# A change to a kernel

A Trainium2 kernel in Tile. Each change is traced through the code before it is run; then its result is given, and at the end why.

## The inputs

From the reference program:

~~~python
D_MODEL = 1024
BATCH = 1
SEQ = 512
DEPTH = 2
GRID_W = 64
CTX_LEN = 256
HEAD_DIM = 64
H_ATT = 6
H_KV = 2
H_RET = 4
H_SSD = 6
SSD_GROUPS = 2
SSD_STATE = 128
SSD_CONV = 5
D_ATT = H_ATT * HEAD_DIM
D_KV = H_KV * HEAD_DIM
D_RET = H_RET * HEAD_DIM
D_SSD = H_SSD * HEAD_DIM
D_XBC = D_SSD + 2 * SSD_GROUPS * SSD_STATE
D_MIX = D_ATT + D_RET + D_SSD
D_FF = 4 * D_MODEL
IN_SPLITS = (D_ATT, D_KV, D_KV, D_RET, D_RET, D_RET, D_RET, D_SSD, D_XBC, 2 * H_SSD)
D_IN = sum(IN_SPLITS)
Q_BLOCK = 128
CHUNK = 128
ROPE_THETA = 10000.0
EPS = 1e-6
F32 = jnp.float32
kernel_name = 'hybrid_parallel_heads_dit_block'
_first_inputs = setup_inputs
_narrow_inputs = setup_inputs
~~~

The reference program's inputs, by name, type and shape:

~~~text
x: float32 [1, 512, 1024]
c: float32 [1, 1024]
ctx: float32 [1, 256, 1024]
c_ctx: float32 [1024]
w_mod: float32 [2, 1024, 6144]
b_mod: float32 [2, 6144]
norm_g: float32 [2, 4, 1024]
w_in: float32 [2, 1024, 2956]
w_out: float32 [2, 1024, 1024]
q_norm_g: float32 [2, 64]
k_norm_g: float32 [2, 64]
ret_decay_logit: float32 [2, 2, 4]
ret_gn_g: float32 [2, 256]
ret_gn_b: float32 [2, 256]
ssd_conv_w: float32 [2, 5, 896]
ssd_conv_b: float32 [2, 896]
ssd_dt_bias: float32 [2, 2, 6]
ssd_a_log: float32 [2, 2, 6]
ssd_d: float32 [2, 6]
ssd_norm_g: float32 [2, 384]
w_ff1: float32 [2, 1024, 4096]
w_ff2: float32 [2, 4096, 1024]
~~~

## The kernel

This version passes the check below. Parts that the changes do not touch are left out, as marked.

~~~python
from contextlib import ExitStack
import numpy as np
import concourse.bass as bass
import concourse.tile as tile
from concourse import mybir
from concourse._compat import with_exitstack
F32 = mybir.dt.float32
F32R = mybir.dt.float32r
F16 = mybir.dt.float16
I32 = mybir.dt.int32
BF16 = mybir.dt.bfloat16
AF = mybir.ActivationFunctionType
ALU = mybir.AluOpType
AX = mybir.AxisListType
PSUM = bass.MemoryType.PSUM
DRAM = bass.MemoryType.DRAM
D = 1024
SEQ = 512
CTX = 256
TOK = SEQ + CTX
DEPTH = 2
KC = D // 128
FF = 4 * D
GRID_W = 64
THETA = 10000.0
EPS = 1e-6
C_ID, C_TU, C_TL, C_COS, C_SIN, C_END = 0, 128, 256, 384, 640, 896
REL = 256
QA, KA, VA, QR, KR, VR, GR, Z0, XBC, DT0 = 0, 384, 512, 640, 896, 1152, 1408, 1664, 2048, 2944
R_B, R_G, R_CW, R_CB, R_SG, R_END = 0, 48, 80, 115, 122, 125
P_QG, P_KG, P_DTB, P_AL, P_RD, P_SD, P_END = 0, 64, 128, 140, 152, 160, 166
# ... lines 32 to 52 left out
def bc(ap, axis, n):
    a = ap.unsqueeze(axis)
    shape = list(a.shape)
    shape[axis] = n
    return a.broadcast_to(shape)
def run(gen, n=99):
    for _ in range(n):
        if next(gen, 0) == 0:
            break
# ... lines 62 to 91 left out
):
    nc = tc.nc
    V, S, G, T = nc.vector, nc.scalar, nc.gpsimd, nc.tensor
    def dump(name, ap):
        if dbg is not None and name in dbg:
            nc.sync.dma_start(dbg[name], ap)
    cp = ctx.enter_context(tc.tile_pool(name="cp", bufs=1))
    sm = ctx.enter_context(tc.tile_pool(name="sm", bufs=2))
    wp = ctx.enter_context(tc.tile_pool(name="wp", bufs=1))
    pp = ctx.enter_context(tc.tile_pool(name="pp", bufs=2, space=PSUM))
    dp = ctx.enter_context(tc.tile_pool(name="dp", bufs=1, space=DRAM))
    def pA(shape, name):
        return pp.tile(shape, F32, tag="pa", name=name)
    def pB(shape, name):
        return pp.tile(shape, F32, tag="pb", name=name)
    def pC(shape, name):
        return pp.tile(shape, F32, tag="pc", name=name)
    ident = cp.tile([128, 128], F32, name="ident")
    nc.sync.dma_start(ident, cst_d[:, C_ID : C_ID + 128])
    sel = cp.tile([128, 4], F32, name="sel")
# ... lines 112 to 115 left out
    for n in (2, 4):
        grp[n] = cp.tile([128, n], F32, name=f"grp{n}")
# ... lines 118 to 120 left out
    epsc = cp.tile([128, 1], F32, name="epsc")
    G.memset(epsc, EPS)
    onehot = cp.tile([128, 12], F32R, name="onehot")
    V.tensor_tensor(onehot, ident[:, 0:12], ident[:, 32:44], ALU.add)
    def transpose(o, i):
        T.transpose(o, i, ident[: i.shape[0], : i.shape[0]])
    def rsqrt(y, xin, n, use):
        h = sm.tile([128, n], F32, tag=f"rh_{use}", name="rq_h", bufs=2 if use in ("x", "qk") else 1)
        t = sm.tile([128, n], F32, tag=f"rt_{use}", name="rq_t", bufs=2 if use in ("x", "qk") else 1)
        i = t.bitcast(I32)
        V.tensor_single_scalar(i, xin.bitcast(I32), 1, ALU.arith_shift_right)
        V.tensor_scalar(y.bitcast(I32), i, -1.0, float(0x5F3759DF), ALU.mult, ALU.add)
        V.tensor_scalar(h, xin, -0.5, None, ALU.mult)
        for _ in range(3):
            if n == 1:
                V.scalar_tensor_tensor(t, y, h, y, ALU.mult, ALU.mult)
            else:
                V.tensor_tensor(t, y, y, ALU.mult)
                V.tensor_tensor(t, t, h, ALU.mult)
            V.scalar_tensor_tensor(y, t, 1.5, y, ALU.add, ALU.mult)
    def rsqrt_mean(y, ssum, use, D=D, n=1):
        h = sm.tile([128, n], F32, tag=f"mh_{use}", name="rm_h", bufs=3 if n == 1 else 1)
        t = sm.tile([128, n], F32, tag=f"mt_{use}", name="rm_t", bufs=3 if n == 1 else 1)
        S.activation(t, ssum, AF.Sqrt, scale=1.0 / D, bias=epsc)
        V.tensor_scalar(h, ssum, -0.5 / D, -0.5 * EPS, ALU.mult, ALU.add)
        V.reciprocal(y, t)
        if n == 1:
            V.scalar_tensor_tensor(t, y, h, y, ALU.mult, ALU.mult)
        else:
            V.tensor_tensor(t, y, y, ALU.mult)
            V.tensor_tensor(t, t, h, ALU.mult)
        V.scalar_tensor_tensor(y, t, 1.5, y, ALU.add, ALU.mult)
    def softplus(y, xin, n):
        e = sm.tile([128, n], F32, tag="sp_e", name="sp_e", bufs=1)
        s = sm.tile([128, n], F32, tag="sp_s", name="sp_s", bufs=1)
        q = sm.tile([128, n], F32, tag="sp_q", name="sp_q", bufs=1)
# ... lines 157 to 168 left out
    def wraw(src, shape, name):
        r = wp.tile([128, 1024], F32, tag="wr", name=f"wr_{name}", bufs=3)
        v = r[:, : shape[1] * shape[2]].rearrange("p (a b) -> p a b", a=shape[1])
        for s_ap, c0, n0 in src:
            nc.sync.dma_start(v[:, :, c0 : c0 + n0], s_ap)
        return v
    def wunit(src, shape, name, lo_eng=None, pool=None):
        h = (pool or wp).tile([128, 2144 if pool is None else 2048], F32R, tag="wh", name=f"wh_{name}", bufs=2 if name[:2] == "o1" and pool else 1 if pool else 3)
        l = (pool or wp).tile([128, 2144 if pool is None else 2048], F32R, tag="wl", name=f"wl_{name}", bufs=2 if name[:2] == "o1" and pool else 1 if pool else 3)
# ... lines 178 to 187 left out
    def wcols(w, k0, cols):
        return lambda a0, an: [(krows(w, k0 + a0, an, c, n), o, n) for c, o, n in cols]
    def krows(w, k0, kn, c0, cn):
        return w[k0 * 128 : (k0 + kn) * 128, c0 : c0 + cn].rearrange("(k p) n -> p k n", p=128)
    crow = sm.tile([R_END, 128], F32, tag="prow", name="crow", bufs=1)[0:16]
# ... lines 193 to 196 left out
    craw = sm.tile([128, 16], F32, tag="craw", name="craw")
    cth = sm.tile([128, 16], F32, tag="cth", name="cth")
    S.activation(craw, cps, AF.Copy, scale=0.5)
    S.activation(cth, craw, AF.Tanh)
    csil = cp.tile([128, KC, 2], F32, name="csil")
    V.scalar_tensor_tensor(csil.rearrange("p k v -> p v k"), cth.rearrange("p (v k) -> p v k", v=2), 1.0,
                           craw.rearrange("p (v k) -> p v k", v=2), ALU.add, ALU.mult)
    chl = cp.tile([128, KC, 4], F32R, name="chl")
    V.tensor_copy(chl[:, :, 0:4:2], csil)
    V.tensor_tensor(chl[:, :, 1:4:2], csil, chl[:, :, 0:4:2].bitcast(F32), ALU.subtract)
    grow = [dp.tile([2, 2, D], F32, name=f"grow{l}") for l in range(DEPTH)]
    pcol = [cp.tile([128, R_END], F32, name=f"pcol{l}") for l in range(DEPTH)]
    abc = [cp.tile([128, 4, KC, 2], F32, name=f"abc{l}") for l in range(DEPTH)]
    def load_pcol(l):
        r = sm.tile([R_END, 128], F32, tag="prow", name=f"prow{l}", bufs=1)
# ... lines 212 to 224 left out
    def mod_cols(l, sec, q, nrow):
# ... lines 226 to 233 left out
        t = sm.tile([128, 2, 4], F32, tag="mc_t", name=f"mc{l}_{sec}")
# ... lines 235 to 239 left out
        else:
            u = sm.tile([128, 4, 4], F32, tag="mc_u", name=f"mu{l}_{sec}")
# ... lines 242 to 251 left out
        else:
# ... lines 253 to 255 left out
            r = sm.tile([R_END, 128], F32, tag="prow", name=f"grow{l}_{sec}", bufs=1)[:8]
# ... lines 257 to 260 left out
    def mod_exact(l, sec, raw, row):
        q = pB([2, 512], f"mq{l}_{sec}")
        for k in range(KC):
            v = raw(f"m{l}_{sec}_{k}")
            nc.sync.dma_start(v, w_mod[l, k * 128 : (k + 1) * 128, sec * 512 : (sec + 1) * 512])
            T.matmul(q, csil[:, k, :], v, start=k == 0, stop=k == KC - 1)
            yield
        r = row([2, 512], f"mr{l}_{sec}")
        S.activation(r, q, AF.Copy)
        mod_cols(l, sec, r, 2)
    def mod_whole(l, sec, row):
        q = pB([2, 512], f"mq{l}_{sec}")
        for u in range(4):
            r = wraw(wcols(w_mod[l], 0, [(sec * 512, 0, 512)])(2 * u, 2), (128, 2, 512), f"m{l}_{sec}_{u}")
            for k in range(2):
                T.matmul(q, csil[:, 2 * u + k, :], r[:, k], start=u + k == 0, stop=u + k == 4)
            if u == 3:
                r = row([2, 512], f"mr{l}_{sec}")
                S.activation(r, q, AF.Copy)
            yield
        mod_cols(l, sec, r, 2)
# ... lines 282 to 318 left out
    def cond_cols(n):
        m = 128 // n
        K = D // m
        r = sm.tile([R_END, 128], F32, tag="prow", name="crow_g", bufs=1)
# ... lines 323 to 327 left out
        a = sm.tile([128, 2 * K], F32, tag=f"cg_a{n}", name="cg_a", bufs=1)
        t = sm.tile([128, 2 * K], F32, tag="cg_t", name="cg_t", bufs=1)
        S.activation(a, q, AF.Copy, scale=0.5)
# ... lines 331 to 333 left out
    def mod_groups(secs, acc, cs):
        n = len(secs)
        m = 128 // n
        for k in range(D // m):
            if k % 2 == 0:
                r2 = wp.tile([128, 1024], F32, tag="wr", name=f"wr_mg{secs[0][0]}_{secs[0][1]}_{k}", bufs=3).rearrange(
# ... lines 340 to 355 left out
        r = sm.tile([128, 2, 4, n], F32, tag="mg_r", name=f"mg{secs[0][0]}_{secs[0][1]}", bufs=1)
# ... lines 357 to 360 left out
    def gate_row(pool, l, which, stream):
        g = pool.tile([128, D], F32, tag="gate", name=f"gr{l}{which}{stream}")
        nc.sync.dma_start(g, grow[l][which, stream].partition_broadcast(128))
        return g
    def norm_stat(src, junk, root=True):
        ss = sm.tile([128, 1], F32, tag="nss", name="nss", bufs=3)
        rs = sm.tile([128, 1], F32, tag="nrs", name="nrs", bufs=3)
        S.activation(junk, src, AF.Square, accum_out=ss)
        if root:
            rsqrt_mean(rs, ss, "n")
            return rs
        V.tensor_scalar(ss, ss, 1.0 / D, EPS, ALU.mult, ALU.add)
        rsqrt(rs, ss, 1, "x")
        return rs
    def modulate(q, xv, tt, l, which, hT, lo_eng=None, ks=(0, KC), cut=KC // 2):
        st = 0 if tt < 4 else 1
        for k in range(*ks):
            A = abc[l][:, 2 * which, k, st : st + 1]
            B = abc[l][:, 2 * which + 1, k, st : st + 1]
# ... lines 380 to 387 left out
    def norm_tile(src, xh, tt, l, which, hT, lo_eng=None, half_bank=None):
        rs = norm_stat(src, xh)
        S.activation(xh, src, AF.Copy, scale=rs)
        if half_bank:
            q = [half_bank([128, 4, 128], f"nps{j}") for j in range(2)]
            q = [q[k // 4][:, k % 4, :] for k in range(KC)]
        else:
            q = pA([128, KC, 128], "nps")
            q = [q[:, k, :] for k in range(KC)]
        for k in range(KC):
            transpose(q[k], xh[:, k * 128 : (k + 1) * 128])
        modulate(q, xh.rearrange("p (k t) -> p k t", k=KC), tt, l, which, hT, lo_eng)
    def mm3(o, a, b, first, last):
        T.matmul(o, a[0], b[0], start=first, stop=False)
        T.matmul(o, a[0], b[1], start=False, stop=False)
        T.matmul(o, a[1], b[0], start=False, stop=last)
    xmid = [dp.tile([TOK, D], F32, name=f"xmid{l}") for l in range(DEPTH)]
    xend = dp.tile([TOK, D], F32, name="xend")
    def rows(ap, tt):
        return ap[tt * 128 : (tt + 1) * 128, :]
    def x_in(l, tt):
        if l == 0:
            return rows(x[0], tt) if tt < 4 else rows(xctx[0], tt - 4)
        return rows(xend, tt)
    def tiles(pool, name, n=6):
        return (pool.tile([128, n, KC, 128], F32R, tag="bigh", name=f"{name}_h"),
                pool.tile([128, n, KC, 128], F32R, tag="bigl", name=f"{name}_l"))
    def big(pool, name, ntok=TOK):
        return (pool.tile([128, KC, ntok], F32R, tag="bigh", name=f"{name}_h"),
                pool.tile([128, KC, ntok], F32R, tag="bigl", name=f"{name}_l"))
    def kv_unit(l):
        return wunit(wcols(w_in[l], 0, [(KA, 0, 256), (DT0, 256, 12)]), (128, 8, 268), f"kv{l}")
    def xbc_unit(l, js, eng=None):
        n = 128 * len(js)
        return wunit(wcols(w_in[l], 0, [(XBC + js[0] * 128, 0, n)]), (128, 8, n), f"xbc{l}{js[0]}", eng)
    def mixers(l, mp, hT, alloc_mix, kvw=None):
        wc = l < DEPTH - 1
        NQ = 6 if wc else 4
        NT = NQ * 128
        t3 = lambda shape, name, dt=F32: mp.tile(shape, dt, tag="t3", name=f"{name}{l}", bufs=4)
        u3 = lambda shape, name, dt=F32: mp.tile(shape, dt, tag="u3", name=f"{name}{l}", bufs=6)
        n9 = lambda shape, name, dt=F32: mp.tile(shape, dt, tag="n9", name=f"{name}{l}", bufs=2)
        m6 = lambda shape, name, dt=F32: mp.tile(shape, dt, tag="m6", name=f"{name}{l}", bufs=3)
        s1 = lambda shape, name, dt=F32: mp.tile(shape, dt, tag="s1", name=f"{name}{l}", bufs=3)
        par = pars[l]
        cst = mp.tile([128, C_END - C_TU], F32, tag="cst", name=f"cst{l}")
# ... lines 434 to 438 left out
        rel = mp.tile([128, REL], F32, tag="rel", name=f"rel{l}")
        nc.sync.dma_start(rel, rel_d)
        qad = dp.tile([TOK, 384], F32, name=f"qad{l}")
        kad = dp.tile([TOK, 128], F32, name=f"kad{l}")
        vad = dp.tile([TOK, 128], F32, name=f"vad{l}")
        qrd = dp.tile([TOK, 256], F32, name=f"qrd{l}")
        krd = dp.tile([TOK, 256], F32, name=f"krd{l}")
        vrd = dp.tile([TOK, 256], F32, name=f"vrd{l}")
        sgd = dp.tile([TOK, 256], F32, name=f"sgd{l}")
        szd = dp.tile([TOK, 384], F32, name=f"szd{l}")
        ssdd = dp.tile([TOK, 384], F32, name=f"ssdd{l}")
        attd = dp.tile([384, TOK], F32, name=f"attd{l}")
        tv = lambda d, n=6: d[0 : n * 128].rearrange("(t p) c -> p t c", p=128)
        v3 = lambda ap: ap.rearrange("p (h d) -> p h d", d=64)
        v4 = lambda ap: ap.rearrange("p (h x d) -> p h x d", x=2, d=32)
        hh, hl = hT
        def tm_group(name, n, cols, nt, consume, banks=(pB,), us=None):
            us = us or [wunit(wcols(w_in[l], 4 * u, cols), (128, 4, n), f"{name}{l}{u}", G if name == "qa" else None) for u in range(2)]
            for tt in range(nt):
                q = banks[tt % len(banks)]([128, 512], f"{name}p{l}{tt}")
                for k in range(KC):
                    u, i = divmod(k, KC // len(us))
                    mm3(q[:, :n], (hh[:, tt, k, :], hl[:, tt, k, :]), (us[u][0][:, i, :], us[u][1][:, i, :]), k == 0, k == KC - 1)
                consume(tt, q)
                yield
        def stage(n, name):
            return mp.tile([128, 512], F32, tag="st", name=f"st_{name}{l}", bufs=3)[:, :n]
        def rope(st, t, nh):
            t2 = s1([128, 384], "rp")[:, : nh * 64]
            sv = sinv[:, t].rearrange("p (x d) -> p x d", x=2)
            G.tensor_tensor(v4(t2)[:, :, :, 0:16], v4(st)[:, :, :, 16:32], bc(sv[:, :, 0:16], 1, nh), ALU.mult)
            G.tensor_tensor(v4(t2)[:, :, :, 16:32], v4(st)[:, :, :, 0:16], bc(sv[:, :, 16:32], 1, nh), ALU.mult)
            G.tensor_tensor(v3(st), v3(st), bc(cosv[:, t], 1, nh), ALU.mult)
            G.tensor_tensor(st, st, t2, ALU.add)
        def qk_norm(q, st, t, nh, goff, ms=None):
            n = nh * 64
            late = ms is not None
            if not late:
                ms = sm.tile([128, 8], F32, tag="qk_m", name="qk_m")[:, :nh]
                rs = sm.tile([128, 8], F32, tag="qk_r", name="qk_r")[:, :nh]
# ... lines 479 to 489 left out
        dtr = cp.tile([128, 6, 12], F32, tag="dtr", name=f"dtr{l}")
        kvr = {}
        kvt = m6([128, 6, 256], "kvt")
        def c_kv(t, q):
            if t % 3 == 0 and l == 0:
                kvr[t // 3] = kvt[:, t : t + 3, :]
            elif t % 3 == 0:
                kvr[t // 3] = wp.tile([128, D], F32, tag="wr", name=f"kvr{l}{t}", bufs=3)[:, 0:768].rearrange(
                    "p (t c) -> p t c", t=3)
            S.activation(kvr[t // 3][:, t % 3, :], q[:, 0:256], AF.Copy)
            V.tensor_tensor(dtr[:, t, :], q[:, 256:268], par[:, P_DTB : P_DTB + 12], ALU.add)
# ... lines 501 to 505 left out
        def kv_post():
            for i in range(2):
# ... lines 508 to 511 left out
                ms = sm.tile([128, 3, 2], F32, tag="km", name=f"km{l}{i}")
                rs = sm.tile([128, 3, 2], F32, tag="kr", name=f"kr{l}{i}")
# ... lines 514 to 524 left out
        def mod_secs(*secs):
            if l == 0:
                for s in secs:
                    yield from (mod_whole if s in (6,7,8,9,) else mod_split)(0, s, lambda shape, name: mp.tile([128, 512], F32, tag="fcol", name=name)[: shape[0]])
        def chain(*gens):
            for g in gens:
                yield from g
        mods_gen = mod_secs(*range(4, 10))
        dtv = mp.tile([128, 6, 12], F32, tag="dtv", name=f"dtv{l}")
        la = mp.tile([128, 6, 12], F32, tag="la", name=f"la{l}")
        fcol = mp.tile([128, 512], F32, tag="fcol", name=f"fcol{l}")[:, :384].rearrange("p (t c) -> p t c", t=6)
        wst = mp.tile([128, 6, 12], F32, tag="wst", name=f"wst{l}")
        dec = mp.tile([128, 6, 12], F32, tag="dec", name=f"dec{l}")
        expf = mp.tile([128, 6, 12], F32, tag="expf", name=f"expf{l}")
        ncol = mp.tile([128, 6, 12], F32, tag="ncol", name=f"ncol{l}")
        frow = u3([128, TOK], "frow", F32R)
        def decays():
            softplus(dtv.rearrange("p a b -> p (a b)"), dtr.rearrange("p a b -> p (a b)"), 72)
            ea = sm.tile([128, 12], F32, tag="ea", name=f"ea{l}")
# ... lines 544 to 567 left out
        BT, CT = {}, {}
# ... lines 569 to 608 left out
        for js in ((3, 4), (5, 6), (0, 1), (2,)):
            h, lo = kvw[1] if js[0] == 3 and len(kvw) > 1 else xbc_unit(l, js)
            for i, j in enumerate(js):
# ... lines 612 to 615 left out
                if j == 5:
                    decays()
        y_tok = n9([128, 6, 384], "y_tok")
        gfb = {}
        def ssd_mask(g):
            q = pA([128, 6, 128], f"G{l}{g}")
            for t in range(NQ):
                T.matmul(q[:, t, :], BT[g][:, tcol(t) : tcol(t) + 128], CT[g][:, tcol(t) : tcol(t) + 128], start=True, stop=True)
            gfb[g] = m6([128, 2, 6, 128], f"gfb{g}")
            V.tensor_tensor(gfb[g][:, 0, :NQ], q[:, :NQ], bc(triu, 1, NQ), ALU.mult)
            V.tensor_tensor(gfb[g][:, 1, :NQ], q[:, :NQ], gfb[g][:, 0, :NQ], ALU.subtract)
        mats = {}
        def ssd_head_a(h):
            g = h // 3
            gf = gfb[g]
            a = t3([128, 6, 128], f"a{h}")
            for d in range(2):
                r = 6 * d + h
                qf = pA([128, 6, 128], f"F{l}{h}{d}")
                qv = qf.rearrange("p a b -> p (a b)")
                oh = onehot[:, r : r + 1].broadcast_to([128, 128])
                T.matmul(qv[:, 0:512], oh, frow[:, 0:512], start=True, stop=True)
                if wc:
                    T.matmul(qv[:, 512:768], oh, frow[:, 512:768], start=True, stop=True)
                for t in range(NQ):
                    if d == 0:
                        S.activation(a[:, t, :], qf[:, t, :], AF.Identity, bias=ncol[:, t, r : r + 1])
                    else:
                        V.scalar_tensor_tensor(a[:, t, :], qf[:, t, :], ncol[:, t, r : r + 1], a[:, t, :], ALU.add, ALU.min)
            S.activation(a[:, :NQ], a[:, :NQ], AF.Exp)
            tb = t3([128, 6, 128], f"tb{h}")
            G.tensor_tensor(tb[:, :NQ], gf[:, 1, :NQ], bc(dtv[:, :NQ, 6 + h], 2, 128), ALU.mult)
            for t in range(NQ):
                V.scalar_tensor_tensor(tb[:, t, :], gf[:, 0, t, :], dtv[:, t, h : h + 1], tb[:, t, :], ALU.mult, ALU.add)
            G.tensor_tensor(tb[:, :NQ], tb[:, :NQ], a[:, :NQ], ALU.mult)
            mats[h] = tb
        def ssd_head_b(h):
            o = 64 * (h % 2)
            xc = slice((h // 2) * 128, (h // 2 + 1) * 128)
            for t0, t1 in ((0, 4), (4, 6))[: 2 if wc else 1]:
                q = pC([128, t1 - t0, 128], f"yi{l}{h}{t0}")
                for t in range(t0, t1):
                    T.matmul(q[:, t - t0, :], mats[h][:, t, :], xs_tok[:, t, xc], start=True, stop=True)
                yv = y_tok[:, t0:t1, h * 64 : (h + 1) * 64]
                V.tensor_tensor(yv, yv, q[:, :, o : o + 64], ALU.add)
        sst = [mp.tile([128, 6, 64], F32, tag=f"S{d}", name=f"S{l}{d}") for d in range(2)]
        orders = ([4, 5, 0, 1, 2, 3], [5, 4, 3, 2, 1, 0])
        def ssd_state(i):
            for d in range(2):
# ... lines 665 to 668 left out
                if i < 5:
                    vw = s1([128, 6, 64], "vw")
                    V.tensor_tensor(vw, v3(xs_tok[:, t]), bc(wst[:, t, hs], 2, 64), ALU.mult)
                if i > 0 and (wc or t < 4):
                    q = pC([128, 6, 64], f"in{l}{d}{i}")
                    for g in range(2):
                        T.matmul(f2(q[:, 3 * g : 3 * g + 3, :]), CT[g][:, tcol(t) : tcol(t) + 128],
                                 f2(st[:, 3 * g : 3 * g + 3, :]), start=True, stop=True)
                    yv = v3(y_tok[:, t])
                    for h in range(6):
                        V.scalar_tensor_tensor(yv[:, h, :], q[:, h, :], expf[:, t, 6 * d + h : 6 * d + h + 1], yv[:, h, :],
                                               ALU.mult, ALU.add)
                if i < 5:
                    q = pC([128, 6, 64], f"ds{l}{d}{i}")
                    for g in range(2):
                        T.matmul(f2(q[:, 3 * g : 3 * g + 3, :]), b_tok[:, t, g * 128 : (g + 1) * 128],
# ... lines 685 to 691 left out
        qss = mp.tile([128, 6, 6], F32, tag="qss", name=f"qss{l}")
        qrs = mp.tile([128, 6, 6], F32, tag="qrs", name=f"qrs{l}")
        G.memset(qss, 1.0)
        def c_qa(t, q):
            st = stage(384, f"qa{t}")
            qk_norm(q[:, 0:384], st, t, 6, P_QG, qss[:, t, :])
            nc.sync.dma_start(tv(qad)[:, t, :], st)
        def c_krv(t, q):
            st = stage(512, f"krv{t}")
            S.activation(st, q, AF.Copy)
            if t < 4:
                rope(st[:, 0:256], t, 4)
            nc.sync.dma_start(tv(krd)[:, t, :], st[:, 0:256])
            nc.sync.dma_start(tv(vrd)[:, t, :], st[:, 256:512])
        def c_qg(t, q):
            st = stage(512, f"qg{t}")
            th = s1([128, 384], f"th{t}")[:, 0:256]
            S.activation(st[:, 0:256], q[:, 0:256], AF.Copy)
            S.activation(th, q[:, 256:512], AF.Tanh, scale=0.5)
            S.activation(st[:, 256:512], q[:, 256:512], AF.Copy, scale=0.5)
            V.scalar_tensor_tensor(st[:, 256:512], th, 1.0, st[:, 256:512], ALU.add, ALU.mult)
            nc.sync.dma_start(tv(sgd)[:, t, :], st[:, 256:512])
            if t < 4:
                rope(st[:, 0:256], t, 4)
            nc.sync.dma_start(tv(qrd)[:, t, :], st[:, 0:256])
        def c_z(t, q):
            st = stage(384, f"zt{t}")
            hz = s1([128, 384], f"zh{t}")
            S.activation(st, q[:, 0:384], AF.Tanh, scale=0.5)
            S.activation(hz, q[:, 0:384], AF.Copy, scale=0.5)
            V.scalar_tensor_tensor(st, st, 1.0, hz, ALU.add, ALU.mult)
            nc.sync.dma_start(tv(szd)[:, t, :], st)
        fill = chain(tm_group("qa", 384, [(QA, 0, 384)], NQ, c_qa), tm_group("z", 384, [(Z0, 0, 384)], NQ, c_z))
        ssd_mask(0)
        ssd_head_a(0)
        ssd_mask(1)
        nf = [1, 1, 1, 1, 1, 1, 1, 1, 1, 1, 1, 1] if wc else [1, 1, 1, 1, 1, 1, 1, 1, 1, 1, 1, 1]
        for h in range(6):
            run(fill, nf[2 * h])
            if h < 5:
                ssd_head_a(h + 1)
            run(fill, nf[2 * h + 1])
            ssd_state(h)
            if h == 0:
                for t in range(NQ):
                    (G, V)[t % 2].tensor_tensor(v3(y_tok[:, t]), v3(xs_tok[:, t]), bc(par[:, P_SD : P_SD + 6], 2, 64), ALU.mult)
            ssd_head_b(h)
        run(fill)
        ssq = sm.tile([128, 6], F32, tag="ssq", name=f"ssq{l}")
        rq = sm.tile([128, 6], F32, tag="rqs", name=f"rqs{l}")
        G.memset(ssq, 1.0)
        for t in range(NQ):
            sz = s1([128, 384], f"sz{t}")
            nc.sync.dma_start(sz, tv(szd)[:, t, :])
            yv = y_tok[:, t, :]
            G.tensor_tensor(yv, yv, sz, ALU.mult)
            S.activation(sz, yv, AF.Square, accum_out=ssq[:, t : t + 1])
        V.tensor_scalar(ssq, ssq, 1.0 / 384, EPS, ALU.mult, ALU.add)
        rsqrt(rq, ssq, 6, "ssd")
        for t in range(NQ):
            S.activation(y_tok[:, t, :], y_tok[:, t, :], AF.Copy, scale=rq[:, t : t + 1])
        nc.sync.dma_start(tv(ssdd, NQ), y_tok[:, :NQ, :])
        def dup_T(d, h, nt, nm):
            dd = t3([128, 6, 2, 64], f"dd{nm}")
            for j in range(2):
                nc.sync.dma_start(dd[:, :nt, j, :], tv(d, nt)[:, :, h * 64 : (h + 1) * 64])
            q = pA([128, TOK], f"dT{nm}{l}")
            for t in range(nt):
                transpose(q[:, t * 128 : (t + 1) * 128], dd[:, t].rearrange("p a b -> p (a b)"))
            return q[:, : nt * 128]
        def stack_k(d, h, nm):
            q = dup_T(d, h, 6, f"k{nm}")
            k1 = u3([128, TOK], f"k1{nm}", F32R)
            S.activation(k1, q, AF.Copy, scale=0.125)
            V.scalar_tensor_tensor(k1[64:128], q[64:128], 0.125, k1[64:128].bitcast(F32), ALU.mult, ALU.subtract)
            return k1
        def split_q(d, h, nm):
            q = dup_T(d, h, NQ, f"q{nm}")
            qh = u3([128, TOK], f"qh{nm}", F32R)
            ql = u3([128, TOK], f"ql{nm}", F32R)
            S.activation(qh[:, :NT], q, AF.Copy)
            V.tensor_tensor(ql[:, :NT], q, qh[:, :NT].bitcast(F32), ALU.subtract)
            return qh, ql
        vraw = t3([128, 6, 128], "vraw")
        nc.sync.dma_start(vraw, tv(vad))
        vat = n9([128, 6, 2, 128], "vat", F32R)
        vr4 = vraw.rearrange("p t (h d) -> p t h d", d=64)
# ... lines 779 to 781 left out
        qsv = qss.rearrange("p a b -> p (a b)")
        V.tensor_scalar(qsv, qsv, 1.0 / 64, EPS, ALU.mult, ALU.add)
        rsqrt(qrs.rearrange("p a b -> p (a b)"), qsv, 36, "qa")
        def att_prep(h):
            if h % 3 == 0:
                ak[h // 3] = stack_k(kad, h // 3, f"a{h // 3}")
            aq[h] = split_q(qad, h, f"a{h}")
        def att_head(h):
            hk = h // 3
            k1 = ak[hk]
            qh, ql = aq[h]
            den = sm.tile([128, 6], F32, tag="den", name=f"den{l}{h}")
            mx = sm.tile([128, 6], F32, tag="mx", name=f"mx{l}{h}")
            odd = h % 2
            main, other = (slice(64, 128), slice(0, 64)) if odd else (slice(0, 64), slice(64, 128))
            for tp in range(NQ // 2):
                k0, nk = (0, 6) if tp < 2 else (4, 2)
                PT = [m6([128, 2, 3, 256], f"PT{h}{tp}{i}", F32R) for i in range(2 if nk == 6 else 1)]
                for t in (2 * tp, 2 * tp + 1):
                    qc = slice(t * 128, (t + 1) * 128)
                    q = pA([128, nk * 128], f"s{l}{h}{t}")
                    for b0 in range(0, nk * 128, 512):
                        b1 = min(b0 + 512, nk * 128)
                        kk = k1[:, k0 * 128 + b0 : k0 * 128 + b1]
                        T.matmul(q[:, b0:b1], qh[:, qc], kk, start=True, stop=False)
                        T.matmul(q[:, b0:b1], ql[:, qc], kk, start=False, stop=True)
                    V.tensor_reduce(mx[:, t : t + 1], q, AX.X, ALU.max, negate=True)
                    p = t3([128, nk, 128], f"P{h}{t}")
                    pf = p.rearrange("p a b -> p (a b)")
                    V.tensor_tensor(mx[:, t : t + 1], mx[:, t : t + 1], qrs[:, t, h : h + 1], ALU.mult)
                    S.activation(pf, q, AF.Exp, bias=mx[:, t : t + 1], scale=qrs[:, t, h : h + 1], accum_out=den[:, t : t + 1])
                    V.reciprocal(den[:, t : t + 1], den[:, t : t + 1])
                    if t % 2:
                        S.activation(pf, pf, AF.Copy, scale=den[:, t : t + 1])
                    else:
                        V.tensor_scalar(pf, pf, den[:, t : t + 1], None, ALU.mult)
                    dc = slice((t % 2) * 128, (t % 2 + 1) * 128)
                    for i in range(len(PT)):
                        n = min(nk, 3)
                        q2 = pC([128, n, 128], f"pt{l}{h}{t}{i}")
                        for kt in range(n):
                            transpose(q2[:, kt, :], p[:, 3 * i + kt, :])
                        S.activation(PT[i][:, 0, :n, dc], q2, AF.Copy)
                        V.tensor_tensor(PT[i][:, 1, :n, dc], q2, PT[i][:, 0, :n, dc].bitcast(F32), ALU.subtract)
                o = pC([128, 256], f"pv{l}{h}{tp}")
                for kt in range(nk):
                    for j in range(2):
                        T.matmul(o, vat[:, k0 + kt, hk, :], PT[kt // 3][:, j, kt % 3, :], start=kt == 0 and j == 0,
                                 stop=kt == nk - 1 and j == 1)
                f = s1([128, 256], f"fo{h}{tp}")[main]
                S.activation(f, o[other], AF.Copy)
                V.tensor_tensor(f, f, o[main], ALU.add)
                nc.sync.dma_start(attd[h * 64 : (h + 1) * 64, tp * 256 : (tp + 1) * 256], f)
                yield
        lg = sm.tile([128, 8], F32, tag="lg", name=f"lg{l}")
        ng = sm.tile([128, 8], F32, tag="ng", name=f"ng{l}")
        nlg = sm.tile([128, 8], F32, tag="nlg", name=f"nlg{l}")
        lgc = sm.tile([128, 4], F32, tag="lgc", name=f"lgc{l}", bufs=1)
        g128 = sm.tile([128, 4], F32, tag="g128", name=f"g128{l}", bufs=1)
        kwt = sm.tile([128, 4, 2], F32, tag="kwt", name=f"kwt{l}", bufs=1)
# ... lines 842 to 845 left out
        V.tensor_copy(lgc[64:128], lg[64:128, 4:8])
        S.activation(g128, lgc, AF.Exp, scale=128.0)
        V.tensor_scalar(kwt[:, :, 0], lg[:, 0:4], rel[:, 127:128], None, ALU.mult)
        V.tensor_scalar(kwt[:, :, 1], nlg[:, 4:8], rel[:, 0:1], None, ALU.mult)
# ... lines 850 to 852 left out
        def ret_decay(h):
            W = n9([128, 2304], f"W{h}")
            V.tensor_scalar(W[:, 256:384], rel[:, 0:128], nlg[:, 4 + h : 5 + h], None, ALU.mult)
            V.scalar_tensor_tensor(W[:, 0:128], rel[:, 0:128], lg[:, h : h + 1], W[:, 256:384], ALU.mult, ALU.min)
            S.activation(W[:, 0:128], W[:, 0:128], AF.Exp)
            S.activation(W[:, 128:256], rel[:, 128:256], AF.Exp, scale=lgc[:, h : h + 1])
            rw[h] = W
        def ret_prep(h):
            W = rw[h]
            dup = [t3([128, 6, 2, 64], f"dd{i}r{h}") for i in "kq"]
            for dd, d, nt in ((dup[0], krd, 6), (dup[1], qrd, NQ)):
                for j in range(2):
                    nc.sync.dma_start(dd[:, :nt, j, :], tv(d, nt)[:, :, h * 64 : (h + 1) * 64])
            kw = W[:, 1152:1920].rearrange("p (t x d) -> p t x d", t=6, x=2)
            G.tensor_tensor(kw, dup[0], bc(bc(kwt[:, h], 1, 6), 3, 64), ALU.mult)
# ... lines 868 to 874 left out
            q2 = u3([128, TOK], f"q2{h}")
            S.activation(kT[:, :NT], ps[0][0:64, :NT], AF.Copy, scale=0.125)
            S.activation(qT[:, :NT], ps[1][0:64, :NT], AF.Copy)
            t128 = lambda ap: ap[:, :NT].rearrange("p (t c) -> p t c", c=128)
# ... lines 879 to 881 left out
        def ret_head(h):
            kT, kw = rk[h]
            qT, q2 = rqq[h]
            W = rw[h]
# ... lines 886 to 889 left out
            R = W[:, 384:1152].rearrange("p (t c) -> p t c", t=6)
            for t0, t1 in ((0, 4), (4, 6))[: 2 if wc else 1]:
                q = pC([128, t1 - t0, 128], f"rs{l}{h}{t0}")
                for t in range(t0, t1):
                    ts = slice(t * 128, (t + 1) * 128)
                    T.matmul(q[:, t - t0], kT[:, ts], qT[:, ts], start=True, stop=True)
                V.tensor_tensor(R[:, t0:t1], q, bc(W[:, 0:128], 1, t1 - t0), ALU.mult)
            ds = pC([128, 6, 64], f"rd{l}{h}")
            for t in range(6):
                T.matmul(ds[:, t], kw[:, t].rearrange("p a b -> p (a b)"), v[:, t], start=True, stop=True)
            yield
            st = mp.tile([128, 6, 64], F32, tag=f"S{h % 2}", name=f"rst{l}{h}")
# ... lines 902 to 911 left out
            yield
            y = pB([128, 6, 64], f"ry{l}{h}")
            for t in range(NQ):
                T.matmul(y[:, t], R[:, t], v[:, t], start=True, stop=False)
# ... lines 916 to 919 left out
            var = sm.tile([128, 6], F32, tag="var", name=f"var{l}{h}")[:, :NQ]
            rs = sm.tile([128, 6], F32, tag="grs", name=f"grs{l}{h}")[:, :NQ]
            S.activation(sq, y[:, :NQ], AF.Square)
            V.tensor_reduce(var, sq, AX.X, ALU.add)
            if True and h == 3:
                rsqrt_mean(rs, var, "gn", 64, NQ)
            else:
                V.tensor_scalar(var, var, 1.0 / 64, EPS, ALU.mult, ALU.add)
                rsqrt(rs, var, NQ, "gn")
            d = ry[pr][:, :NQ, h % 2, :]
            V.tensor_tensor(d, y[:, :NQ], bc(rs, 2, 64), ALU.mult)
# ... lines 931 to 934 left out
        def ret_gain(h):
            hs = slice(h * 64, (h + 1) * 64)
            gb = s1([128, 2, 64], f"gb{h}")
            for i, ap in enumerate((ret_gn_g[l], ret_gn_b[l])):
                nc.sync.dma_start(gb[:, i], ap[hs].partition_broadcast(128))
            a, b = (ryt[h % 2][:, c : c + 384].rearrange("p (t d) -> p t d", d=64)[:, :NQ] for c in (768, 1152))
            nc.sync.dma_start(a, tv(sgd, NQ)[:, :, hs])
            G.tensor_tensor(b, a, bc(gb[:, 1], 1, NQ), ALU.mult)
            G.tensor_tensor(a, a, bc(gb[:, 0], 1, NQ), ALU.mult)
            gs[h] = (a, b)
        def centre_v(h):
            v = vrr[:, :, h * 64 : (h + 1) * 64]
            mu = sm.tile([128, 6], F32, tag="mu", name=f"mu{l}{h}")
            V.tensor_reduce(mu, v, AX.X, ALU.add)
            V.tensor_scalar(mu, mu, 1.0 / 64, None, ALU.mult)
            V.tensor_tensor(v, v, bc(mu, 2, 64), ALU.subtract)
        def put(kc, q, scale=None, lo_eng=None):
            hi = mh[:, kc, :NT]
            S.activation(hi, q, AF.Copy, scale=1.0 if scale is None else scale)
            if scale is None:
                (lo_eng or V).tensor_tensor(ml[:, kc, :NT], q, hi.bitcast(F32), ALU.subtract)
            else:
                V.scalar_tensor_tensor(ml[:, kc, :NT], q, scale, hi.bitcast(F32), ALU.mult, ALU.subtract)
        def put_tok(kc, f):
            q = pA([128, TOK], f"sT{l}{kc}")
            for t in range(NQ):
                transpose(q[:, t * 128 : (t + 1) * 128], f[:, t, :])
            put(kc, q[:, :NT], None if kc < 5 else pcol[l][:, R_SG + kc - 5 : R_SG + kc - 4])
        def put_ssd(j):
            f = t3([128, 6, 128], f"fr{j}")
            nc.sync.dma_start(f[:, :NQ], tv(ssdd, NQ)[:, :, j * 128 : (j + 1) * 128])
            put_tok(5 + j, f)
        def put_att(j):
            f = t3([128, TOK], f"fa{j}")
            nc.sync.dma_start(f[:, :NT], attd[j * 128 : (j + 1) * 128, :NT])
            put(j, f[:, :NT], None, G)
        fill = chain(tm_group("krv", 512, [(KR, 0, 512)], 6, c_krv, (pB, pC)),
                     tm_group("qg", 512, [(QR, 0, 256), (GR, 256, 256)], NQ, c_qg), mods_gen)
        att_prep(0)
        for h in range(6):
            if h < 5:
                att_prep(h + 1)
            else:
                ret_decay(0)
            for _ in att_head(h):
                run(fill, 1)
        mixT = alloc_mix()
        mh, ml = mixT
        vrr = m6([128, 6, 256], "vrr")
        nc.sync.dma_start(vrr, tv(vrd))
        ret_prep(0)
        centre_v(0)
# ... lines 987 to 990 left out
        for h in range(4):
            if h == (3, 2)[l] and l in (0,1,):
                wpre = wout_units(l, (0,))
            if h == (3, 3)[l] and wpre:
                wo = wout_begin(l, mixT, wpre, 6)
            if h < 3:
                ret_decay(h + 1)
                ret_prep(h + 1)
                centre_v(h + 1)
            for i, _ in enumerate(ret_head(h)):
                run(fill, 5)
                if i == 1:
                    ret_gain(h)
                if i in (0,2) and puts:
                    puts.pop(0)()
                run(wo, 2)
        run(fill)
        run(wo)
        return mixT, wpre
    WO_ORDER = [5, 6, 7, 0, 1, 2, 3, 4]
    def wout_unit(l, half, u, pool=None):
        return wunit(wcols(w_out[l], 4 * u, [(half * 512, 0, 512)]), (128, 4, 512), f"o{l}{half}{u}", None, pool)
    def wout_units(l, halves):
        us = {(half, u): wout_unit(l, half, u) for half in halves for u in ((1, 0) if half == 0 else (1,))}
        return us, [None, None], [0, 0]
    def wout_part(mixT, us, q, half, k, cols, first, last):
        mh, ml = mixT
        h, lo = us[half, k // 4]
        mm3(q, (mh[:, k, cols], ml[:, k, cols]), (h[:, k % 4, :], lo[:, k % 4, :]), first, last)
    def wout_begin(l, mixT, pre, n):
        us, q, done = pre
        for i in range(n):
            half, j = divmod(i, 6)
            if i == 0:
                t = pA([128, 2, 512], f"op{l}0")
                q[:] = [t[:, 0], t[:, 1]]
            wout_part(mixT, us, q[half], half, WO_ORDER[j], slice(0, 128), j == 0, False)
            done[half] = j + 1
            yield
    def wout_phase(l, cpool, mixT, h2T):
        NQ = 6 if l < DEPTH - 1 else 4
        mixT, wpre = mixT
        us, q0, done = wpre or ({}, [None, None], [0, 0])
        for half in range(2):
            for u in (1, 0):
                if (half, u) not in us:
                    us[half, u] = wout_unit(l, half, u, cpool if half == 1 and (u == 0 or l == 1) else None)
        for tt in range(NQ):
            cols = slice(tt * 128, (tt + 1) * 128)
# ... lines 1040 to 1043 left out
            for half in range(2):
                d = done[half] if tt == 0 else 0
                q.append(q0[half] if tt == 0 and q0[0] is not None else (pB, pC)[tt % 2]([128, 512], f"op{l}{half}{tt}"))
                for i in range(d, KC):
                    wout_part(mixT, us, q[half], half, WO_ORDER[i], cols, i == 0, i == KC - 1)
            last = tt == NQ - 1
            if last:
                pre = ff_begin(l, h2T)
            sandwich(cpool, q, g1, x_in(l, tt), rows(xmid[l], tt), tt, l, 1, h2T, V, 2, pC if last else None)
        for i in range(2, len(pre[1])):
            ff1_part(pre[1][i], h2T, pre[0][i // 2], i % 2, 0, 256)
        return pre
    def sandwich(pool, o, gate, xsrc, xdst, tt, nl, nwhich, hT, eng, bufs=2, half_bank=None, geng=None):
        xt = pool.tile([128, D], F32, tag="xt", name="xt", bufs=bufs)
        t = pool.tile([128, D], F32, tag="tt", name="tt", bufs=bufs)
        nc.sync.dma_start(xt, xsrc)
        geng = geng or V
        junk = pool.tile([128, 512], F32, tag="junk", name="junk", bufs=2)
        ss = sm.tile([128, 2], F32, tag="oss", name="oss", bufs=3)
        rs = sm.tile([128, 1], F32, tag="ors", name="ors", bufs=3)
        hv = (slice(0, 512), slice(512, 1024))
        for j in range(2):
            S.activation(junk, o[j], AF.Square, accum_out=ss[:, j : j + 1])
        for j in range(2):
            geng.tensor_tensor(t[:, hv[j]], o[j], gate[:, hv[j]], ALU.mult)
        V.tensor_tensor(ss[:, 0:1], ss[:, 0:1], ss[:, 1:2], ALU.add)
        rsqrt_mean(rs, ss[:, 0:1], "o")
        for cs in hv if hT is None and tt == SEQ // 128 - 1 else (slice(0, D),):
            V.scalar_tensor_tensor(xt[:, cs], t[:, cs], rs, xt[:, cs], ALU.mult, ALU.add)
            nc.sync.dma_start(xdst[:, cs], xt[:, cs])
        if hT is not None:
            norm_tile(xt, t, tt, nl, nwhich, hT, eng, half_bank)
    def load_w1(l, b, v, eng=None):
        return wunit(wcols(w_ff1[l], 0, [(b * 512 + v * 256, 0, 256)]), (128, 8, 256), f"f{l}{b}{v}", eng)
    def ff1_part(q, h2T, w, fc, t0, t1):
        hh, hl = h2T
        wh, wl = w
        fs = slice(fc * 128, (fc + 1) * 128)
        ts = slice(t0 // 128, t1 // 128)
        qv = q[:, t0:t1].rearrange("p (t c) -> p t c", c=128)
        for k in range(KC):
            mm3(qv, (wh[:, k, fs], wl[:, k, fs]), (hh[:, ts, k, :], hl[:, ts, k, :]), k == 0, k == KC - 1)
# ... lines 1086 to 1098 left out
    def ff_phase(l, fp, h2T, pre, alloc_next):
        wc = l < DEPTH - 1
        NQ = 6 if wc else 4
        NT = NQ * 128
        kvw = []
        acc = [fp.tile([128, D], F32, tag="acc", name=f"acc{l}{t}", bufs=NQ) for t in range(NQ)]
        NB = FF // 512
        w1, qpre = pre
        secs = [[(0, 10), (0, 11)]] + [[(1, s + i) for i in range(4)] for s in range(0, 12, 4)] if wc else []
        ga = lambda m, s: fp.tile([128, 2, 512], F32, tag="ga", name=f"ga{m}_{s}", bufs=2)
        cs = {n: cond_cols(n) for n in (2, 4)} if wc else None
        mods_gen = (y for s in secs for y in mod_groups(s, ga(*s[0]), cs[len(s)]))
        for b in range(NB):
# ... lines 1112 to 1114 left out
            for v in range(2):
                w = (w1[v] if v < len(w1) else load_w1(l, 0, 1)) if b == 0 else w1 if v == 0 else load_w1(l, b, 1)
                for fc in range(2):
# ... lines 1118 to 1125 left out
                    uh = fp.tile([128, NT], F32R, tag="uh", name=f"uh{l}", bufs=4)
                    ul = fp.tile([128, NT], F32R, tag="ul", name=f"ul{l}", bufs=4)
                    r = fp.tile([128, D], F32, tag="xt", name=f"r{l}", bufs=3)[:, :NT]
# ... lines 1129 to 1138 left out
            def ff2(tt, fpart):
                cols = slice(tt * 128, (tt + 1) * 128)
                if tt not in qs:
                    qs[tt] = [P([128, 512], f"f2{l}{b}{tt}{half}") for half, P in enumerate((pB, pC))]
                for half in range(2):
                    ns = slice(half * 512, (half + 1) * 512)
                    for f in fpart:
                        mm3(qs[tt][half], (uu[f][0][:, cols], uu[f][1][:, cols]),
                            (w2[f // 2][0][:, f % 2, ns], w2[f // 2][1][:, f % 2, ns]), f == 0, f == 3)
# ... lines 1148 to 1176 left out
    def load_par(l):
        pars[l] = cp.tile([128, P_END], F32, tag="par", name=f"par{l}")
        for o, n, ap in (
            (P_QG, 64, q_norm_g[l]),
            (P_KG, 64, k_norm_g[l]),
            (P_DTB, 12, dt_bias[l].rearrange("a b -> (a b)")),
            (P_AL, 12, a_log[l].rearrange("a b -> (a b)")),
            (P_RD, 8, ret_decay[l].rearrange("a b -> (a b)")),
            (P_SD, 6, ssd_d[l]),
        ):
            nc.sync.dma_start(pars[l][:, o : o + n], ap.partition_broadcast(128))
    def start(mp, hT):
        raws = [lambda name, tag=tag, n=n: mp.tile([128, 776], F32, tag=tag, name=name, bufs=n)[:, :512]
                for tag, n in (("u3", 6), ("t3", 4))]
        acc = mp.tile([128, 1536], F32, tag="m6", name="acc_m", bufs=3)[:, :1024].rearrange("p (s n) -> p s n", s=2)
        def weave(a, b):
            for _ in a:
                next(b, None)
                yield
            yield from b
        row = lambda shape, name: mp.tile([128, 512], F32, tag="fcol", name=name)[: shape[0]]
        def gens():
            yield from mod_exact(0, 0, raws[0], row)
            yield from weave(mod_exact(0, 2, raws[0], row), mod_sums(0, 1, acc, raws[1]))
            yield from mod_exact(0, 3, raws[1], row)
        gemv = gens()
        kvw = []
        big9 = [mp.tile([128, 2304], F32, tag="n9", name=f"x9{i}", bufs=2) for i in range(2)]
        big6 = [mp.tile([128, 1536], F32, tag="m6", name=f"x6{i}", bufs=3) for i in range(2)]
        xT = [b[:, o : o + D] for b, o in ((big9[0], 0), (big9[0], D), (big9[1], 0), (big9[1], D), (big6[0], 0), (big6[1], 0))]
        ss = sm.tile([128, 6], F32, tag="xss", name="xss", bufs=1)
        rs = sm.tile([128, 6], F32, tag="xrs", name="xrs", bufs=1)
# ... lines 1209 to 1238 left out
    L = ExitStack()
    pa = L.enter_context(tc.tile_pool(name="pa", bufs=1))
    hT = tiles(pa, "h0")
    with tc.tile_pool(name="m0", bufs=1, side="right") as mp:
# ... lines 1243 to 1245 left out
    R = ExitStack()
    pr = R.enter_context(tc.tile_pool(name="pr", bufs=1, side="right"))
    h2T = tiles(pr, "h20")
    with tc.tile_pool(name="c0", bufs=1) as cpool:
# ... lines 1250 to 1253 left out
    with tc.tile_pool(name="f0", bufs=1) as fp:
        hT, kvw = ff_phase(0, fp, h2T, pre, lambda: tiles(pr, "h1"))
    dump("h1", hT[0].bitcast(F32))
    with tc.tile_pool(name="m1", bufs=1) as mp:
        mixT = mixers(1, mp, hT, lambda: big(pr, "mix1", SEQ), kvw)
    dump("mix1", mixT[0][0].bitcast(F32))
    L = ExitStack()
    pa = L.enter_context(tc.tile_pool(name="pa1", bufs=1))
    h2T = tiles(pa, "h21", 4)
    with tc.tile_pool(name="c1", bufs=1) as cpool:
        pre = wout_phase(1, cpool, mixT, h2T)
    R.close()
    with tc.tile_pool(name="f1", bufs=1, side="right") as fp:
        ff_phase(1, fp, h2T, pre, None)
    L.close()
_INS = ["x", "c", "ctx", "c_ctx", "w_mod", "b_mod", "norm_g", "w_in", "w_out", "q_norm_g", "k_norm_g",
        "ret_decay_logit", "ret_gn_g", "ret_gn_b", "ssd_conv_w", "ssd_conv_b", "ssd_dt_bias", "ssd_a_log",
        "ssd_d", "ssd_norm_g", "w_ff1", "w_ff2"]
def kernel(**inputs):
# ... lines 1273 to 1279 left out
    aps = [nc.dram_tensor(n, a.shape, mybir.dt.from_np(a.dtype), kind="ExternalInput").ap() for n, a in arrays.items()]
    o = nc.dram_tensor("out_0_dram", (1, SEQ, D), F32, kind="ExternalOutput").ap()
# ... lines 1282 to 1286 left out
~~~

## The check

Each version is built for the chip and then run in the instruction-level simulator with its race detector on. The run must end, and the outputs must be finite and agree with the reference within bounds. A version can fail by a data race, a semaphore race, a deadlock, NaN or inf, wrong values, a read of memory that it has not written, or a refusal by the build. The simulator fills memory that was never written with NaN and refuses most reads of bytes that still belong to an earlier tile. Tile gives a tile its slot at its first write; tiles of one tag take their slots in the order in which the code first writes them, while other ready work may be reordered; a deadlock over slots is found when the kernel is built.

## Change 1, to the kernel above

~~~diff
--- before.py
+++ after.py
@@ -721,7 +721,9 @@
             S.activation(hz, q[:, 0:384], AF.Copy, scale=0.5)
             V.scalar_tensor_tensor(st, st, 1.0, hz, ALU.add, ALU.mult)
             nc.sync.dma_start(tv(szd)[:, t, :], st)
-        fill = chain(tm_group("qa", 384, [(QA, 0, 384)], NQ, c_qa), tm_group("z", 384, [(Z0, 0, 384)], NQ, c_z))
+        krv = tm_group("krv", 512, [(KR, 0, 512)], 6, c_krv)
+        z = tm_group("z", 384, [(Z0, 0, 384)], NQ, c_z)
+        fill = chain(tm_group("qa", 384, [(QA, 0, 384)], NQ, c_qa), z if l == 0 else (next(krv) for _ in range(2)))
         ssd_mask(0)
         ssd_head_a(0)
         ssd_mask(1)
@@ -737,20 +739,23 @@
                     (G, V)[t % 2].tensor_tensor(v3(y_tok[:, t]), v3(xs_tok[:, t]), bc(par[:, P_SD : P_SD + 6], 2, 64), ALU.mult)
             ssd_head_b(h)
         run(fill)
-        ssq = sm.tile([128, 6], F32, tag="ssq", name=f"ssq{l}")
-        rq = sm.tile([128, 6], F32, tag="rqs", name=f"rqs{l}")
-        G.memset(ssq, 1.0)
-        for t in range(NQ):
-            sz = s1([128, 384], f"sz{t}")
-            nc.sync.dma_start(sz, tv(szd)[:, t, :])
-            yv = y_tok[:, t, :]
-            G.tensor_tensor(yv, yv, sz, ALU.mult)
-            S.activation(sz, yv, AF.Square, accum_out=ssq[:, t : t + 1])
-        V.tensor_scalar(ssq, ssq, 1.0 / 384, EPS, ALU.mult, ALU.add)
-        rsqrt(rq, ssq, 6, "ssd")
-        for t in range(NQ):
-            S.activation(y_tok[:, t, :], y_tok[:, t, :], AF.Copy, scale=rq[:, t : t + 1])
-        nc.sync.dma_start(tv(ssdd, NQ), y_tok[:, :NQ, :])
+        def ssd_gate():
+            ssq = sm.tile([128, 6], F32, tag="ssq", name=f"ssq{l}")
+            rq = sm.tile([128, 6], F32, tag="rqs", name=f"rqs{l}")
+            G.memset(ssq, 1.0)
+            for t in range(NQ):
+                sz = s1([128, 384], f"sz{t}")
+                nc.sync.dma_start(sz, tv(szd)[:, t, :])
+                yv = y_tok[:, t, :]
+                G.tensor_tensor(yv, yv, sz, ALU.mult)
+                S.activation(sz, yv, AF.Square, accum_out=ssq[:, t : t + 1])
+            V.tensor_scalar(ssq, ssq, 1.0 / 384, EPS, ALU.mult, ALU.add)
+            rsqrt(rq, ssq, 6, "ssd")
+            for t in range(NQ):
+                S.activation(y_tok[:, t, :], y_tok[:, t, :], AF.Copy, scale=rq[:, t : t + 1])
+            nc.sync.dma_start(tv(ssdd, NQ), y_tok[:, :NQ, :])
+        if l == 0:
+            ssd_gate()
         def dup_T(d, h, nt, nm):
             dd = t3([128, 6, 2, 64], f"dd{nm}")
             for j in range(2):
@@ -968,16 +973,18 @@
             f = t3([128, TOK], f"fa{j}")
             nc.sync.dma_start(f[:, :NT], attd[j * 128 : (j + 1) * 128, :NT])
             put(j, f[:, :NT], None, G)
-        fill = chain(tm_group("krv", 512, [(KR, 0, 512)], 6, c_krv, (pB, pC)),
-                     tm_group("qg", 512, [(QR, 0, 256), (GR, 256, 256)], NQ, c_qg), mods_gen)
+        qg = tm_group("qg", 512, [(QR, 0, 256), (GR, 256, 256)], NQ, c_qg)
+        fill = chain(krv, qg, mods_gen) if l == 0 else chain(z, krv, qg)
         att_prep(0)
         for h in range(6):
             if h < 5:
                 att_prep(h + 1)
             else:
                 ret_decay(0)
-            for _ in att_head(h):
+            for i, _ in enumerate(att_head(h)):
                 run(fill, 1)
+                if l and h * 2 + i == 5:
+                    ssd_gate()
         mixT = alloc_mix()
         mh, ml = mixT
         vrr = m6([128, 6, 256], "vrr")
~~~

### Trace

1. The diff, in order.
   - Hunk 1: `krv` and `z` become named generators. `krv` loses `(pB, pC)` and keeps the default `(pB,)`. In layer 0 the first `fill` is still qa then z. In layer 1 it is qa then two trips of `krv`. Touched: tags `wh`, `wl`, `wr`, `pb`, `pc`, `st`, `s1`; DRAM `krd`, `vrd`, `szd`.
   - Hunk 2: the SSD gate block becomes `ssd_gate()`, called in place only for l == 0. Touched: `y_tok` (tag `n9`), `ssq`, `rqs`, `s1`, `szd`, `ssdd`.
   - Hunk 3: the second `fill` is `chain(krv, qg, mods_gen)` in layer 0 and `chain(z, krv, qg)` in layer 1. The attention loop gains `enumerate`, and for l == 1 it calls `ssd_gate()` when `h * 2 + i == 5`.

2. Layer 0, trips. A generator body does not start until its first `next`, so `krv` allocates nothing until the second `fill` reaches it. The order qa, z, krv, qg, mods is as before. Only the PSUM banks change: all six krv outputs now come from `pb` with two slots, where they alternated between `pb` and `pc`. Each `q` is fully read by `c_krv` before the next but one is needed, and those reads depend only on `st` slots drained by stores. No cycle arises there.

3. Layer 1, first `fill`. `wc` is false, so NQ = 4. The head loop calls `run(fill, 1)` twelve times; qa gives 4 trips and the generator expression gives 2. `next(krv)` runs to the `yield` after `consume(tt, q)`, so tiles t = 0 and 1 are done. `run(fill)` then finds it empty. `krv` itself stays suspended with t = 2..5 to come, and it keeps its `us`.

4. What does the suspended `krv` hold? `tm_group` executes `us = us or [wunit(...) for u in range(2)]`, two units. Each `wunit` makes one `h` with tag `wh` and one `l` with tag `wl`. With `pool` None the expression `bufs=2 if name[:2] == "o1" and pool else 1 if pool else 3` gives 3. So krv0 and krv1 take two of the three slots of each tag. The rest of `wunit` is left out, but the two allocations and their `bufs` are printed. For t = 2..5 the same units are read again: `divmod(k, 4)` gives u = 0 for k = 0..3 and u = 1 for k = 4..7, so neither is released before the t = 5 matmuls.

5. Layer 1, second `fill`: `chain(z, krv, qg)`. The first `run(fill, 1)` starts z, which asks for z0 and z1. First-write order on `wh` is qa0, qa1, krv0, krv1, z0, z1. The qa units release after qa's t = 3. Then the slots are krv0, krv1, z0, and z1 needs a fourth. Which of the three can release first?
   - z0 releases after z's t = 3 matmuls, because each z tile reads `us[0]` for k = 0..3.
   - krv0 and krv1 release after krv's t = 5 matmuls, traced after all four z trips.

6. Can the scheduler escape by moving krv t = 2..5 ahead of z? Their outputs are `pb` tiles, `banks=(pB,)` for both groups, and `pp` has `bufs=2`. Tiles of one tag are first written in code order, so krv t = 2 comes after z t = 0, 1, 2, 3.
   - z t = 0 and t = 1 can begin with k = 0..3 on z0 alone, occupying both `pb` slots.
   - z t = 2 needs a `pb` slot back. That needs z t = 0 finished and consumed, and its k = 4..7 matmuls read `us[1]`, which is z1.
   - So z1 waits for krv's release (or z0's), krv t = 2 waits behind z t = 2 on `pb`, z t = 2 waits for z t = 0, and z t = 0 waits for z1. z0's release equally needs z t = 3, hence z1. The cycle closes on every choice of slot.

7. Could another holder have freed a slot, or could the pool be larger? Earlier `wh` users in layer 1 (kv, xbc, qa) only consume slots; even with all of them released, three slots are the total. The old arrangement never had more than one group's two units plus one incoming unit before the older group was finished, and three slots served that. Suspending a group and starting another is what makes four necessary together. The same count applies to `wl`.

8. The gate's position. With two yields per head, `h * 2 + i == 5` is h = 2, i = 1, reached after six `run(fill, 1)` calls: four for z and two for krv (t = 2, 3). All four `szd` tiles are thus traced as stored before `ssd_gate` loads `tv(szd)[:, t, :]`, and those dependencies are tracked by Tile. `z` resolves in the enclosing scope and is never started earlier in layer 1. Initialisation and names are sound there.

9. `y_tok` in layer 1 lives longer. The next `n9` tiles are `vat`, before the attention loop, and `W0`, at h = 5. `W0` comes after the gate at h = 2, so it can receive the slot that `y_tok` leaves. The `n9` tag has two slots, so `vat` must have the slot other than `y_tok`'s; the allocation of the remaining early tiles is partly left out, so no further claim is made. `ssdd` is stored by the gate before the later `put_ssd` loads.

10. Operands. The moved gate uses the same instructions: GpSimd multiplies `y_tok` with `sz`, both in SBUF, which respects the Trainium skill's PSUM page in that GpSimd cannot access PSUM. The krv outputs in `pb` are [128, 512] fp32, 2 KiB, exactly one bank. Dropping `mods_gen` for l == 1 loses nothing, since `mod_secs` yields only when `l == 0`.

11. Weighing. Step 6 is a slot cycle that holds on any allowed schedule: four `wh` tiles needed at once from three slots, with the escape closed by `pb` ordering. It is met when the slots are allocated at build, before any value is computed. The gate's data path in steps 8 and 9 shows no earlier fault. The forecast is a deadlock over slots in layer 1, at z1.

Verdict before the run: it deadlocks (chance of passing: 4 in 100).

### Result

The version deadlocked.

~~~text
DeadlockException: Deadlock detected!
Tile wh_z11_11335 (needed by I-11339, InstActivation from kernel.py::185) is waiting for a slot of tag 'wh' of pool 'wp' (bufs=3); all of that tag's slots are held by wh_krv10_10847, wh_krv11_10857, wh_z10_11325.
Tile wr_qg10_2_12230 (needed by I-12231, InstDMACopy from kernel.py::173) is waiting for a slot of tag 'wr' of pool 'wp' (bufs=3); all of that tag's slots are held by wr_qg10_0_12225, wr_z11_0_11337, wr_z11_2_11341.
Tile zp12_11551 (needed by I-11552, InstMatmult from kernel.py::401) is waiting for a slot of tag 'pb' of pool 'pp' (bufs=2); all of that tag's slots are held by zp10_11345, zp11_11441.
Tile W01_12388 (needed by I-12392, InstActivation from kernel.py::863) is waiting for a slot of tag 'n9' of pool 'm1' (bufs=2); all of that tag's slots are held by vat1_11162, y_tok1_10544.
Tile pt1120_11595 (needed by I-11596, InstMatmult from kernel.py::126) is waiting for a slot of tag 'pc' of pool 'pp' (bufs=2); all of that tag's slots are held by pv101_11424, pv110_11534.
Tile P221_11812 (needed by I-11814, InstActivation from kernel.py::817) is waiting for a slot of tag 't3' of pool 'm1' (bufs=4); all of that tag's slots are held by P121_11590, P131_11613, P201_11713, P211_11736.
If the tiles on a line above must be live at the same time, raise bufs= for their tag or give some of them another tag.
  line 1289, in kernel: with tile.TileContext(nc) as tc:
~~~

## Trying a fix

Steps 5 and 6 found it: `wh_z11_11335` waits while `wh_krv10_10847`, `wh_krv11_10857` and `wh_z10_11325` hold the three `wh` slots. A repair must finish the suspended `krv` before `z` starts, and move the gate behind z's new last trip; a fourth slot would only cost space.

~~~diff
--- before.py
+++ after.py
@@ -975,5 +975,5 @@
             put(j, f[:, :NT], None, G)
         qg = tm_group("qg", 512, [(QR, 0, 256), (GR, 256, 256)], NQ, c_qg)
-        fill = chain(krv, qg, mods_gen) if l == 0 else chain(z, krv, qg)
+        fill = chain(krv, qg, mods_gen) if l == 0 else chain(krv, z, qg)
         att_prep(0)
         for h in range(6):
@@ -984,5 +984,5 @@
             for i, _ in enumerate(att_head(h)):
                 run(fill, 1)
-                if l and h * 2 + i == 5:
+                if l and h * 2 + i == 7:
                     ssd_gate()
         mixT = alloc_mix()
~~~

The four remaining `krv` trips release both units before z1 needs a slot. Four `z` trips then end at index 7, just before the gate, and four `qg` trips fill the twelve attention trips. `y_tok` lives two trips longer but still ends before `W0` at h = 5. The gate's `s1` tiles keep code order behind finished producers. The left-out lines remain a small risk, and rounding is unchanged. Chance of passing: 91 in 100.

The patched version passed the check.

The run confirms that finishing `krv` before `z` removes the cycle and that the gate still works two trips later; it was not run on a chip. The patch cures the fault. It gives up starting z ahead of krv's last four tiles, and keeps the early krv trips and the deferred gate. The try's "must" is too strong: a fourth slot for both `wh` and `wl` would give z1 the slot that it waits for. That was not tried, and whether the space for it is there was not tested.

## Why change 1 failed

The deciding rule is that tiles of one tag are first written in code order, and that a slot returns only after its holder's last use. Tile applies it while ordering the instructions. Before the change each group in a `chain` ran to its last tile before the next one started, so the older group's units could always be released to the newer.

On a chip. The build stops while the instructions are being ordered, so no program exists and nothing reaches a chip.

The trace in hindsight. The forecast was right. Steps 4 to 6 decided it, and they hold. Step 4 rests partly on the left-out body of `wunit`, though the tag and count are printed. The result settles step 6's question whether the scheduler could escape. Step 9's doubt about early `n9` tiles is settled by the message, which shows `vat` and `y_tok` in the two slots. The patched version passed with the gate at index 7, where all four z tiles are again traced before it.

To carry over. When a change suspends a generator that holds tiles and starts another on the same tag, count the tiles both need at once against `bufs`, and check whether the suspended one's remaining outputs queue behind the newcomer's on another tag.
